# A change to a kernel

A Trainium2 kernel in raw Bass for eight cores. Each change is traced through the code before it is run; then its result is given, and at the end why.

## The inputs

From the reference program:

~~~python
D_MODEL = 1024
BATCH = 1
SEQ = 1024
DEPTH = 1
N_POOL_GROUPS = 4
POOL_WINDOWS = (2, 4, 8, 16)
D_POOL = D_MODEL // 2
POOL_GROUP_DIM = D_POOL // N_POOL_GROUPS
HEAD_DIM = 64
D_ATTN = D_MODEL - D_POOL
N_HEADS = D_ATTN // HEAD_DIM
D_MIX = D_POOL + D_ATTN
D_IN = D_POOL + 3 * D_ATTN
D_FF = ((8 * D_MODEL // 3 + 255) // 256) * 256
CONV_WIDTH = 3
Q_BLOCK = 128
N_MOD = 6
EPS = 1e-6
kernel_name = "hybrid_pool_stickbreaking_convffn_adaln"
_drawn_inputs = setup_inputs
def setup_inputs(seed: int = 0) -> dict:
    key = jax.random.key(seed)
    ks = jax.random.split(key, 20)
    f32 = jnp.float32
    n = lambda k, shape, s: jax.random.normal(k, shape, f32) * s
    return {
        "x": n(ks[0], (BATCH, SEQ, D_MODEL), 1.0),
        "c": n(ks[1], (BATCH, D_MODEL), 1.0),
        "ada_w": n(ks[2], (DEPTH, D_MODEL, N_MOD * D_MODEL), 0.5 * D_MODEL ** -0.5),
        "ada_b": n(ks[3], (DEPTH, N_MOD * D_MODEL), 0.02),
        "norm1_g": 1.0 + n(ks[4], (DEPTH, D_MODEL), 0.05),
        "w_in": n(ks[5], (DEPTH, D_MODEL, D_IN), D_MODEL ** -0.5),
        "pool_w": n(ks[6], (DEPTH, N_POOL_GROUPS, POOL_GROUP_DIM, POOL_GROUP_DIM), POOL_GROUP_DIM ** -0.5),
        "pool_b": n(ks[7], (DEPTH, N_POOL_GROUPS, POOL_GROUP_DIM), 0.02),
        "pool_scale": 1.0 + n(ks[8], (DEPTH, D_POOL), 0.1),
        "q_norm_g": 1.0 + n(ks[9], (DEPTH, HEAD_DIM), 0.05),
        "k_norm_g": 1.0 + n(ks[10], (DEPTH, HEAD_DIM), 0.05),
        "attn_out_g": 1.0 + n(ks[11], (DEPTH, N_HEADS, HEAD_DIM), 0.05),
        "w_out": n(ks[12], (DEPTH, D_MIX, D_MODEL), D_MIX ** -0.5),
        "norm2_g": 1.0 + n(ks[13], (DEPTH, D_MODEL), 0.05),
        "w_up": n(ks[14], (DEPTH, D_MODEL, 2 * D_FF), D_MODEL ** -0.5),
        "conv_w": n(ks[15], (DEPTH, CONV_WIDTH, 2 * D_FF), CONV_WIDTH ** -0.5),
        "conv_b": n(ks[16], (DEPTH, 2 * D_FF), 0.02),
        "w_down": n(ks[17], (DEPTH, D_FF, D_MODEL), D_FF ** -0.5),
    }
def setup_inputs(seed=0):
    import zlib
    import numpy as np
    out = dict(_drawn_inputs(seed))
    spreads = {}
    factors = {'norm1_g': 3.821,
     'pool_b': 8.0,
     'pool_scale': 3.098,
     'q_norm_g': 8.0,
     'k_norm_g': 8.0,
     'attn_out_g': 5.294,
     'norm2_g': 3.852,
     'conv_b': 8.0}
    for name, (base, spread) in spreads.items():
        noise = np.random.default_rng([zlib.crc32(name.encode()), seed]).standard_normal(out[name].shape)
        drawn = base * np.exp(spread * noise) if base else spread * noise
        out[name] = __import__('jax').numpy.asarray(drawn.astype(out[name].dtype))
    for name, factor in factors.items():
        out[name] = (out[name] * factor).astype(out[name].dtype)
    return out
~~~

## The kernel

This version passes the check below. Parts that the changes do not touch are left out, as marked.

~~~python
from contextlib import ExitStack
import numpy as np
import concourse.bass as bass
from concourse import mybir
F32 = mybir.dt.float32
F32R = mybir.dt.float32r
BF16 = mybir.dt.bfloat16
ALU = mybir.AluOpType
ACT = mybir.ActivationFunctionType
AXIS = mybir.AxisListType
P = 128
CORES = 8
S = 1024
D = 1024
KT = D // P
DP = 512
GROUPS = 4
POOL_WINDOWS = (2, 4, 8, 16)
HEADS, HD = 8, 64
PAIRS = HEADS * HD // P
DFF = 2816
FT = DFF // P
NB = S // P
CONV_HALO = 2
HALO = 18
Q = P + CONV_HALO
OWN = P + HALO
QOFF = HALO - CONV_HALO
EPS = 1e-6
MASKED = -1e30
CH = 1024
HALF = 512
UNIT_HEADS = ((0, 3), (3, 6), (6, 8))
UNIT_COLS = tuple((a * Q, b * Q) for a, b in UNIT_HEADS)
NU = len(UNIT_HEADS)
SCALE1, SHIFT1, GATE1, SHIFT2, SCALE2, GATE2 = range(6)
ADA_ORDER = (1, 0, 2, 3, 4, 5)
QUARTERS, GATE2_STEPS = 4, 3
KEYS_FIRST, VALUES_FIRST = (1, 2, 3, 4, 0), 3
EARLY = len(KEYS_FIRST)
X_ORDER = (1, 2, 0, 3, 4, 5, 6, 7)
X_NTH = {b: n + 1 for n, b in enumerate(X_ORDER)}
K_NTH = {b: n + 1 for n, b in enumerate(KEYS_FIRST + (5, 6, 7))}
KBUFS = 5
XBUFS = 5
X_HOME = {**{b: (b, XBUFS + b) for b in range(EARLY)}, 5: (0, 1), 6: (2, 3), 7: (4, XBUFS + 4)}
FILL = [(kind, b, k) for kind, b in (("k", 5), ("v", 5), ("k", 6), ("v", 6), ("k", 7), ("v", 7)) for k in range(KT)]
FILL_TO = {1: (5, 10), 2: (15, 20), 3: (25, 30), 4: (34, 39), 5: (44, 48)}
POOL_IN = 1
DOWN_LAG = 2
SUMS_IN = ((16, 17), (18, 19, 20, 21), (22, 23, 24, 25), (26, 27, 28, 29), (30, 31, 32, 33), (34, 35, 36, 37), (38, 39), ())
OUT_FIRST = 3
KEY_ROWS_IN = ((2,), (3, 4), (5,), (6,), (), (7,), (), ())
VALUE_ROWS_IN = ((0, 1), (2, 3), (4,), (5,), (6,), (7,), (), ())
GATE2_IN = {6: 0, 9: 1, 12: 2, 15: 3}
FIRST = (("c", KT), ("ident", P))
PAR = (("expmask", NB), ("valid", 1), ("ada_b", 5 * KT), ("n1", KT), ("n2", KT), ("pool_b", GROUPS), ("pool_s", GROUPS),
       ("out_g", PAIRS), ("q_g", 1), ("k_g", 1), ("conv_w", 3 * 2 * FT), ("conv_b", 2 * FT))
TAB = (("headavg", P), ("keep", Q), ("invcnt", GROUPS * Q))
TAB2 = (("tri", P), ("mask0", Q), ("mask1", Q))
def columns_of(fields):
    cols, end = {}, 0
    for name, n in fields:
        cols[name] = slice(end, end + n)
        end += n
    return cols, end
FIRST_COL, FIRST_END = columns_of(FIRST)
PAR_COL, PAR_END = columns_of(PAR)
TAB_COL, TAB_END = columns_of(TAB)
# ... lines 70 to 79 left out
        s += ([("x", 7)] if b == 2 else []) + [("ada", n) for n in SUMS_IN[b]]
    s += [("out", m) for m in range(OUT_FIRST)] + [("ada", n) for n in SUMS_IN[6]]
    s += [("out", m) for m in range(OUT_FIRST, KT)]
    for f in range(FT):
        s += [("gate", f), ("val", f), ("down", f)]
        if f % 2 and f < 2 * QUARTERS:
            s += [("gate2", f - 1), ("gate2", f)]
    return s
STREAM = weight_stream()
ROWS_IN = ("x", "xr")
RING0 = 5
RING1 = 16
def hybrid_layer(nc, w, cb, xb, xr, xo, first, par, tab, tab2, g2b, pw, out):
    with ExitStack() as ctx:
        base = (nc.sbuf_base + 31) // 32 * 32
        top = [base]
        def at(name, shape, dt, off):
            return nc.alloc_sbuf_tensor_at(name, shape, dt, offset=off)
        def take(nbytes):
            off = top[0]
            top[0] = (off + nbytes + 31) // 32 * 32
            assert top[0] <= 229368, top[0]
            return off
        def new(name, shape, dt=F32):
            n = 4 if dt != BF16 else 2
            for d in shape[1:]:
                n *= d
            return at(name, shape, dt, take(n))
        first_sb, par_sb, tab_sb = new("first", [P, FIRST_END]), new("params", [P, PAR_END]), new("tables", [P, TAB_END])
        ones = new("ones", [P, P])
        tri, negones = new("tri_r", [P, P], F32R), new("negones", [P, P], F32R)
        zeros_b, ident_b = new("zeros_b", [P, 512], BF16), new("ident_b", [P, P], BF16)
        mask_b = [new(f"mask_b{b}", [P, Q], BF16) for b in range(2)]
        c_act, c_row = new("c_act", [P, KT]), new("c_row", [P, D])
        mod_sum = new("mod_sum", [P, 5 * KT])
        modc = new("modc", [P, 5 * KT])
        gain = new("gain", [P, 2 * KT])
        qk_gain = new("qk_gain", [P, 1])
        x_own = new("x_own", [P, KT, OWN])
        ring = [new(f"ring{j}", [P, CH]) for j in range(RING0)]
        kv_at = take(4 * KT * HALF * 4)
        wk_hi, wk_lo, wv_hi, wv_lo = (at(name, [P, KT, HALF], F32R, kv_at + KT * HALF * 4 * j)
                                      for j, name in enumerate(("wk_hi", "wk_lo", "wv_hi", "wv_lo")))
        ring += [at(f"ring{RING0 + j}", [P, CH], F32, kv_at + 4 * CH * j) for j in range(RING1)]
        x_at = take(2 * XBUFS * KT * P * 4)
        x_buf = lambda name, j, shape, dt, off=0: at(name, shape, dt, x_at + 4 * KT * P * j + off)
        x_hi = [x_buf(f"x_hi{b}", X_HOME[b][0], [P, KT, P], F32R) for b in range(NB)]
        x_lo = [x_buf(f"x_lo{b}", X_HOME[b][1], [P, KT, P], F32R) for b in range(NB)]
        v_rows = [x_buf(f"v_rows{b}", XBUFS + b % 4, [P, HALF], F32, HALF * 4 * (b // 4)) for b in range(NB)]
        h_at = take(4 * KT * OWN)
        h_own, mix = at("h_own", [P, KT, OWN], F32, h_at), at("mix", [P, KT, Q], F32, h_at)
        sq = at("sq", [P, KT, OWN], F32, h_at)
        win_a = at("win_a", [P, GROUPS, OWN], F32, h_at)
        win_b = at("win_b", [P, GROUPS, OWN], F32, h_at + 4 * GROUPS * OWN)
        xss, rstd_x = new("xss", [P, NB]), new("rstd_x", [P, NB])
        shift_b = new("shift_b", [P, 2 * HALF])
        q_pad = new("q_pad", [P, HEADS, Q])
        k_at = take(KBUFS * HALF * 4)
        k_rows = [at(f"k_rows{j}", [P, HALF], F32, k_at + HALF * 4 * j) for j in range(KBUFS)]
        kn_at = take(2 * HALF * 4)
        kn = [at(f"kn{j}", [P, HALF], F32, kn_at + HALF * 4 * j) for j in range(2)]
        ksq = kn
        kT_at = take(2 * HALF * 4)
        kT = [at(f"kT{j}", [P, HALF], F32, kT_at + HALF * 4 * j) for j in range(2)]
        ksum, krstd = new("ksum", [P, HEADS]), new("krstd", [P, HEADS])
        shift_sum = [at("shift_sum_k", [P, HALF], F32, k_at), at("shift_sum_v", [P, HALF], F32, kT_at + HALF * 4)]
        rstd_own = at("rstd_own", [P, OWN], F32, kT_at + HALF * 4)
        tab2_sb = at("tables2", [P, TAB2_END], F32, kn_at + HALF * 4)
        u_cols = new("u_cols", [P, GROUPS, OWN])
        z_at = take(8 * HEADS * Q * 4)
        zbuf = lambda name, j, dt=F32: at(name, [P, HEADS * Q], dt, z_at + HEADS * Q * 4 * j)
        soft, loss, later, attn = zbuf("soft", 0), zbuf("loss", 1), zbuf("later", 2), zbuf("attn", 3)
        loss_hi, loss_lo = zbuf("loss_hi", 4, F32R), zbuf("loss_lo", 5, F32R)
        later_hi, later_lo = zbuf("later_hi", 6, F32R), zbuf("later_lo", 7, F32R)
        ring += [at(f"w_key{j}", [P, CH], F32, z_at + 4 * CH * j) for j in range(KT // 2)]
        ring += [at(f"w_value{j}", [P, CH], F32, z_at + 4 * CH * (KT // 2 + j)) for j in range(KT // 2)]
        qsq = at("qsq", [P, PAIRS * Q], F32, z_at)
        wpool, gate2_b = x_buf("wpool", 0, [P, GROUPS, P], F32), x_buf("gate2_b", 2, [P, D], F32)
        acc = [x_buf(f"gate2_acc{j}", 3, [P, 2, 256], F32, 2048 * j) for j in range(2)]
        osq = x_buf("osq", XBUFS + 4, [P, PAIRS * Q], F32)
        x2T, h2 = zbuf("x2T", 0), zbuf("h2", 1)
        sq2 = zbuf("sq2", 2)
        x2_rows = at("x2_rows", [P, D], F32, z_at + HEADS * Q * 4 * 3)
        out_rows = at("out_rows", [P, D], F32, z_at + HEADS * Q * 4 * 4)
        rstd2 = at("rstd2", [P, Q], F32, z_at + HEADS * Q * 4 * 5)
        wd_hi = [x_buf(f"wd_hi{n}", j, [P, D], F32R) for n, j in enumerate((0, 1, 4))]
        wd_lo = [x_buf(f"wd_lo{n}", XBUFS + j, [P, D], F32R) for n, j in enumerate((0, 1, 4))]
        ffn_at = z_at + HEADS * Q * 4 * 6
        ffn = lambda name, j, n=2, dt=F32: [at(f"{name}{i}", [P, P], dt, ffn_at + 4 * P * (j + i)) for i in range(n)]
        cgate, cval, silu, ff = ffn("cgate", 0), ffn("cval", 2), ffn("silu", 4), ffn("ff", 6)
        ff_hi, ff_lo = ffn("ff_hi", 8, 1 + DOWN_LAG, F32R), ffn("ff_lo", 9 + DOWN_LAG, 1 + DOWN_LAG, F32R)
        ps = ctx.enter_context(nc.psum_tensor("ps", [P, 8, 512], F32))
        KP, VP, KTB, Z0, O0 = 0, 1, 2, 3, 6
        def c_(name, a=0, b=None):
            t, sl = ((par_sb, PAR_COL[name]) if name in PAR_COL else (tab_sb, TAB_COL[name]) if name in TAB_COL else
                     (first_sb, FIRST_COL[name]))
            return t[:, sl.start + a:(sl.stop if b is None else sl.start + b)]
        def bc(ap, shape, axis):
            return ap.unsqueeze(axis).broadcast_to(shape)
        ident, headavg = c_("ident"), c_("headavg")
        def sem(name):
            return ctx.enter_context(nc.semaphore(name))
        s_cb, s_first = sem("c_rows_in"), sem("first_in")
        s_par, s_avg, s_tab, s_tab2 = sem("params_in"), sem("head_average_in"), sem("tables_in"), sem("copied_tables_in")
        s_xo, s_g2b, s_pw, s_out = (sem("x_own_in"), sem("gate2_bias_in"), sem("pool_weights_in"), sem("rows_stored"))
        s_ring = [sem(f"ring_in{j}") for j in range(len(ring))]
        s_fill, s_setup = sem("fills_done"), sem("constants_ready")
        s_cact, s_crow = sem("c_act_ready"), sem("c_row_ready")
        s_adasum, s_g2sum = sem("modulation_summed"), sem("gate2_summed")
        s_gain, s_shift, s_mod, s_g2 = (sem("gain_ready"), sem("shift_ready"), sem("modulation_ready"),
                                        sem("gate2_piece_ready"))
        s_sq, s_ms, s_msread, s_rstd = (sem("own_squares_ready"), sem("own_mean_squares_ready"),
                                        sem("own_mean_squares_read"), sem("own_rstd_ready"))
        s_ownnorm, s_hown = sem("own_x_normed"), sem("h_own_ready")
        s_xhi, s_xlo = sem("x_hi_ready"), sem("x_split")
        s_xsq, s_rstdln, s_rstdx = sem("row_squares_summed"), sem("row_rstd_half"), sem("row_rstd_ready")
        s_wkhi, s_wklo, s_wvhi, s_wvlo = (sem("wk_hi_ready"), sem("wk_split"), sem("wv_hi_ready"), sem("wv_split"))
        s_shk, s_shv = sem("shift_products_k_summed"), sem("shift_products_v_summed")
        s_shps, s_shb = sem("shift_row_in_psum"), sem("shift_row_ready")
        s_qk, s_used = sem("q_products"), sem("u_weights_used")
        s_qsq, s_qms, s_qrstd, s_qpad, s_ucols = (sem("q_squared"), sem("q_mean_squares"), sem("q_rstd"), sem("q_ready"),
                                                  sem("u_ready"))
        s_k, s_v, s_kev, s_vev = sem("k_in_psum"), sem("v_in_psum"), sem("k_rows_ready"), sem("v_rows_ready")
        s_kraw, s_vraw = sem("k_raw_out_of_psum"), sem("v_raw_out_of_psum")
        s_ksq, s_ksum, s_krstd, s_kn = sem("k_squared"), sem("k_square_sums"), sem("k_rstd"), sem("k_normed")
        s_kturn, s_kT = sem("k_turned"), sem("kT_ready")
        s_z, s_abs, s_exp, s_ln, s_loss = (sem("scores_ready"), sem("abs_ready"), sem("exp_ready"), sem("softlog_ready"),
                                           sem("loss_ready"))
        s_losshi, s_losslo, s_laterhi, s_laterlo = (sem("loss_hi_ready"), sem("loss_lo_ready"), sem("later_hi_ready"),
                                                    sem("later_lo_ready"))
        s_later, s_e, s_attn, s_av = sem("later_ready"), sem("exponent_ready"), sem("attn_ready"), sem("attn_used")
        s_pool, s_pooled, s_y, s_mixp = (sem("pool_step"), sem("pooled_ready"), sem("pool_map_in_psum"),
                                         sem("pool_mix_ready"))
        s_osq, s_oms, s_orstd, s_mixo = sem("o_squared"), sem("o_mean_squares"), sem("o_rstd"), sem("o_mix_ready")
        s_proj, s_x2, s_sq2, s_ms2, s_rstd2, s_h2a, s_h2 = (
            sem("out_proj_in_psum"), sem("x2_ready"), sem("x2_squared"), sem("x2_mean_squares"), sem("x2_rstd"),
            sem("h2_scaled"), sem("h2_ready"))
        s_xturn, s_xrows = sem("x2_turned"), sem("x2_rows_ready")
        s_gate, s_val = sem("gate_in_psum"), sem("val_in_psum")
        s_cbase, s_ctap, s_conv = sem("conv_base_ready"), sem("conv_tap_added"), sem("conv_ready")
        s_silu, s_ff, s_ffhi, s_fflo = sem("silu_ready"), sem("ff_ready"), sem("ff_hi_ready"), sem("ff_lo_ready")
        s_wdhi, s_wdlo, s_down = sem("wd_hi_ready"), sem("wd_split"), sem("down_used")
        s_fin, s_rows = sem("ffn_gated"), [sem(f"out_quarter{j}_ready") for j in range(QUARTERS)]
        s_dchain = sem("vector_chain")
        slot_of, fill_of, prev_in = {}, {}, {}
        kv_end = STREAM.index(("out", OUT_FIRST))
        W_SLOT = RING0 + RING1
        fills, holder, n_ring = [0] * len(ring), {}, 0
        for n, chunk in enumerate(STREAM):
            if chunk[0] == "wk":
                j = W_SLOT + chunk[1]
            elif chunk[0] == "wv":
                j = W_SLOT + KT // 2 + chunk[1]
            elif n < kv_end:
                j = n_ring % RING0
                n_ring += 1
            else:
                m = (n - kv_end) % (RING0 + RING1)
                j = RING0 + m if m < RING1 else (n_ring + m - RING1) % RING0
            slot_of[chunk], prev_in[chunk] = j, holder.get(j)
# ... lines 240 to 242 left out
        def arrived(chunk):
            return s_ring[slot_of[chunk]], fill_of[chunk]
# ... lines 245 to 254 left out
        def raw(chunk, k=None):
            t = ring[slot_of[chunk]]
            return t[:, :] if k is None else t[:, P * k:P * k + P]
        def half_of(kind, k):
            return raw((kind, k // 2))[:, HALF * (k % 2):HALF * (k % 2) + HALF]
        def flat(ap):
            return ap.rearrange("p a b -> p (a b)")
        def uc(g):
            return slice(*UNIT_COLS[g])
        def zps(g):
            a, b = UNIT_COLS[g]
            return ps[:, Z0 + g, 0:b - a]
        def k_ps(b):
            return ps[:, (Z0 + 2, VP, O0, O0 + 1, KP)[b] if b < EARLY else KP, :]
        def v_ps(b):
            return ps[:, (VP, O0, O0 + 1, KP)[b] if b < 4 else VP, :]
        def proj_ps(m):
            return ps[:, KP + m // 3, Q * (m % 3):Q * (m % 3) + Q]
        def y_ps(g):
            return ps[:, VP if g < 3 else KP, Q * (g % 3):Q * (g % 3) + Q]
        def quarter(j):
            return slice(256 * j, 256 * j + 256)
        def residual(engine, j):
            cols = quarter(j)
            return engine.tensor_tensor(out_rows[:, cols], out_rows[:, cols], x2_rows[:, cols], ALU.add)
        def x_cols(b):
            if b == 0:
                return x_own[:, :, HALO:], x_hi[0][:, :, :], x_lo[0][:, :, :]
            return raw(("x", b)), flat(x_hi[b][:, :, :]), flat(x_lo[b][:, :, :])
        def up_ps(f, half):
            return ps[:, Z0 + f % 3 if half == 0 else (KTB, O0, O0 + 1)[f % 3], 0:Q]
        gate2_tile = {j: f for f, j in GATE2_IN.items()}
        def gate2_ps(f):
            return ps[:, (KTB, O0, O0 + 1)[f % 3], 256:512]
# ... lines 289 to 329 left out
        def _(pool):
# ... lines 331 to 335 left out
            def chained(ins):
                ins.then_inc(s_pool, 1)
                steps[0] += 1
                pool.wait_ge(s_pool, steps[0])
            def pooling():
# ... lines 341 to 351 left out
                for win, g0 in ((a, 0), (b, 1)):
                    chained(g_.tensor_tensor(win[:, g0::2, QOFF:], win[:, g0::2, QOFF:], inv[:, g0::2, :], ALU.mult))
                    g_.tensor_tensor(u[:, g0::2, QOFF:], win[:, g0::2, QOFF:], u[:, g0::2, QOFF:],
                                     ALU.subtract).then_inc(s_pooled, 1)
            def gate2_sums(j):
                a, summed = acc[j % 2], GATE2_STEPS * j
# ... lines 358 to 385 left out
        def _(act):
# ... lines 387 to 391 left out
            def wk_high(k):
                act.wait_ge(*arrived(("wk", k // 2)))
                act.wait_ge(s_gain, k + 1)
                a_.activation(wk_hi[:, k, :], half_of("wk", k), ACT.Identity, scale=gain[:, k:k + 1]).then_inc(s_wkhi, 1)
            def wv_high(k):
                act.wait_ge(*arrived(("wv", k // 2)))
                a_.activation(wv_hi[:, k, :], half_of("wv", k), ACT.Identity, scale=gain[:, k:k + 1]).then_inc(s_wvhi, 1)
            def x_high(b):
                if b == 0:
# ... lines 401 to 405 left out
                src, hi, _ = x_cols(b)
                a_.activation(hi, src, ACT.Identity).then_inc(s_xhi, 1)
            def own_squares():
                a_.activation(sq[:, :, :], x_own[:, :, :], ACT.Square).then_inc(s_sq, 1)
            def own_rstd():
                act.wait_ge(s_ms, 1)
                a_.activation(rstd_own[:, :], ps[:, KTB, 0:OWN], ACT.Ln, bias=EPS, scale=1.0 / D).then_inc(s_msread, 1)
                act.wait_ge(s_msread, 1)
                a_.activation(rstd_own[:, :], rstd_own[:, :], ACT.Exp, scale=-0.5).then_inc(s_rstd, 1)
            def own_tile(k):
                act.wait_ge(s_ownnorm, 1)
                act.wait_ge(s_shift, k + 1)
                n = KT * SHIFT1 + k
                a_.activation(h_own[:, k, :], h_own[:, k, :], ACT.Identity, scale=gain[:, k:k + 1],
                              bias=modc[:, n:n + 1]).then_inc(s_hown, 1)
            def row_rstd(b):
                act.wait_ge(*arrived(("xr", b)))
                a_.activation(raw(("xr", b)), raw(("xr", b)), ACT.Square, accum_out=xss[:, b:b + 1]).then_inc(s_xsq, 1)
                act.wait_ge(s_xsq, b + 1)
                a_.activation(rstd_x[:, b:b + 1], xss[:, b:b + 1], ACT.Ln, bias=EPS, scale=1.0 / D).then_inc(s_rstdln, 1)
                act.wait_ge(s_rstdln, b + 1)
                a_.activation(rstd_x[:, b:b + 1], rstd_x[:, b:b + 1], ACT.Exp, scale=-0.5).then_inc(s_rstdx, 1)
            def shift_row(half):
                act.wait_ge(s_shps, half + 1)
                a_.activation(shift_b[:, HALF * half:HALF * half + HALF], ps[:, KTB, :], ACT.Identity).then_inc(s_shb, 1)
            def query_squares():
                act.wait_ge(s_qk, KT)
                for bank, n, lo in ((Z0, 3 * Q, 0), (Z0 + 1, Q, 3 * Q)):
                    a_.activation(qsq[:, lo:lo + n], ps[:, bank, 0:n], ACT.Square).then_inc(s_qsq, 1)
            def query_rstd():
                for j, (bank, n, lo) in enumerate(((Z0 + 2, 3 * Q, 0), (KTB, Q, 3 * Q))):
                    act.wait_ge(s_qms, j + 1)
                    a_.activation(qsq[:, lo:lo + n], ps[:, bank, 0:n], ACT.Ln, bias=EPS).then_inc(s_qrstd, 1)
                act.wait_ge(s_qrstd, 2)
                a_.activation(qsq[:, :], qsq[:, :], ACT.Exp, scale=-0.5).then_inc(s_qrstd, 1)
            def pooled_input(j, bank, a, b):
                act.wait_ge(s_used, (3, 4)[j])
                a_.activation(u_cols[:, a:b, :], ps[:, bank, 0:(b - a) * OWN].rearrange("p (g t) -> p g t", t=OWN),
                              ACT.Identity).then_inc(s_ucols, 1)
            def key_raw(b):
                act.wait_ge(s_k, K_NTH[b])
                a_.activation(k_rows[b][:, :], k_ps(b), ACT.Identity).then_inc(s_kraw, 1)
            def value_raw(b):
                act.wait_ge(s_v, b + 1)
                a_.activation(v_rows[b][:, :], v_ps(b), ACT.Identity).then_inc(s_vraw, 1)
            def key_squares(b):
                act.wait_ge(s_kev, b + 1)
                if b == 1:
                    act.wait_ge(s_setup, 6)
                if b >= 2:
                    act.wait_ge(s_kturn, b - 1)
                a_.activation(ksq[b % 2][:, :], k_rows[b % KBUFS][:, :], ACT.Square).then_inc(s_ksq, 1)
            def key_rstd(b):
                act.wait_ge(s_ksum, b + 1)
                if b:
                    act.wait_ge(s_kn, b)
                a_.activation(krstd[:, :], ksum[:, :], ACT.Ln, bias=EPS, scale=1.0 / HD).then_inc(s_krstd, 1)
                act.wait_ge(s_krstd, 2 * b + 1)
                a_.activation(krstd[:, :], krstd[:, :], ACT.Exp, scale=-0.5).then_inc(s_krstd, 1)
            def key_cols(b):
                act.wait_ge(s_kturn, b + 1)
                if b >= 2:
                    act.wait_ge(s_z, NU * (b - 1))
                a_.activation(kT[b % 2][:, :], ps[:, KTB, :], ACT.Identity).then_inc(s_kT, 1)
            def softlog(b):
                for g in range(NU):
                    act.wait_ge(s_z, NU * b + g + 1)
                    if b:
                        act.wait_ge(s_loss, NU * (b - 1) + g + 1)
                    a_.activation(soft[:, uc(g)], zps(g), ACT.Abs).then_inc(s_abs, 1)
                for g in range(NU + 1):
                    if g < NU:
                        act.wait_ge(s_abs, NU * b + g + 1)
                        a_.activation(soft[:, uc(g)], soft[:, uc(g)], ACT.Exp, scale=-1.0).then_inc(s_exp, 1)
                    if g:
                        act.wait_ge(s_exp, NU * b + g)
                        a_.activation(soft[:, uc(g - 1)], soft[:, uc(g - 1)], ACT.Ln, bias=1.0).then_inc(s_ln, 1)
            def loss_high(b):
                for g in range(NU):
                    act.wait_ge(s_loss, NU * b + g + 1)
                    if b:
                        act.wait_ge(s_e, NU * (b - 1) + g + 1)
                    a_.activation(loss_hi[:, uc(g)], loss[:, uc(g)], ACT.Identity).then_inc(s_losshi, 1)
            def weights(b):
                for g in range(NU):
                    act.wait_ge(s_e, NU * b + g + 1)
                    if b:
                        act.wait_ge(s_av, b)
                    a_.activation(attn[:, uc(g)], zps(g), ACT.Exp, bias=c_("expmask", b, b + 1)).then_inc(s_attn, 1)
            def later_high(b):
                for g in range(NU):
                    act.wait_ge(s_later, NU * b + g + 1)
                    act.wait_ge(s_e, NU * b + g + 1)
                    a_.activation(later_hi[:, uc(g)], later[:, uc(g)], ACT.Identity).then_inc(s_laterhi, 1)
            x_high(1)
            wk_high(0)
            x_high(2)
            x_high(0)
            wk_high(1)
            x_high(3)
            wk_high(2)
            own_squares()
            x_high(4)
            for k in range(3, 6):
                wk_high(k)
            own_rstd()
            for k in range(6, KT):
                wk_high(k)
            for k in range(4):
                wv_high(k)
            for b in KEYS_FIRST[:4]:
                key_raw(b)
            for k in range(KT):
                own_tile(k)
                if k < 4:
                    wv_high(4 + k)
            row_rstd(0)
            query_squares()
            shift_row(0)
            value_raw(0)
            key_squares(0)
            row_rstd(1)
            key_rstd(0)
            query_rstd()
            key_cols(0)
            value_raw(1)
            value_raw(2)
            key_squares(1)
            key_rstd(1)
            row_rstd(2)
            for b in range(NB):
                softlog(b)
                loss_high(b)
                if b == 0:
                    shift_row(1)
                    value_raw(3)
                if b + 1 < NB:
                    key_cols(b + 1)
                if b < 3:
                    x_high(b + 5)
                weights(b)
                if b + 1 < NB:
                    later_high(b)
                if b == 0:
                    value_raw(4)
                    pooled_input(0, O0, 0, 3)
                    pooled_input(1, O0 + 1, 3, 4)
                    row_rstd(3)
                    row_rstd(4)
                if b + 2 < NB:
                    key_squares(b + 2)
                    key_rstd(b + 2)
                if b == 1:
                    for n in (5, 6, 7):
                        row_rstd(n)
            act.wait_ge(s_av, NB)
            for j in range(2):
                a_.activation(osq[:, 2 * Q * j:2 * Q * j + 2 * Q], ps[:, O0 + j, 0:2 * Q], ACT.Square).then_inc(s_osq, 1)
            for j in range(2):
                act.wait_ge(s_oms, j + 1)
                sl = osq[:, 2 * Q * j:2 * Q * j + 2 * Q]
                a_.activation(sl, ps[:, Z0 + j, 0:2 * Q], ACT.Ln, bias=EPS).then_inc(s_orstd, 1)
                act.wait_ge(s_orstd, 2 * j + 1)
# ... lines 569 to 579 left out
            for j in range(2):
                act.wait_ge(s_xturn, j + 1)
                a_.activation(x2_rows[:, 512 * j:512 * j + 512], ps[:, O0 + j, :], ACT.Identity).then_inc(s_xrows, 1)
            def conv_base(f, half, src, dst, ready):
                j = FT * half + f
                act.wait_ge(ready, f + 1)
                if f >= 2:
                    act.wait_ge(s_ff, f - 1)
                a_.activation(dst[f % 2][:, :], src[:, CONV_HALO:], ACT.Identity,
                              scale=c_("conv_w", 2 * 2 * FT + j, 2 * 2 * FT + j + 1),
                              bias=c_("conv_b", j, j + 1)).then_inc(s_cbase, 1)
            def ff_high(f):
                act.wait_ge(s_ff, f + 1)
                if f > DOWN_LAG:
                    act.wait_ge(s_down, f - DOWN_LAG)
                a_.activation(ff_hi[f % (DOWN_LAG + 1)][:, :], ff[f % 2][:, :], ACT.Identity).then_inc(s_ffhi, 1)
            for f in range(FT):
                conv_base(f, 0, up_ps(f, 0), cgate, s_gate)
# ... lines 598 to 600 left out
                if f > DOWN_LAG:
                    act.wait_ge(s_down, f - DOWN_LAG)
                a_.activation(wd_hi[f % (DOWN_LAG + 1)][:, :], raw(("down", f)), ACT.Identity).then_inc(s_wdhi, 1)
                act.wait_ge(s_conv, 2 * f + 1)
                a_.activation(silu[f % 2][:, :], cgate[f % 2][:, :], ACT.Silu).then_inc(s_silu, 1)
# ... lines 606 to 608 left out
        def _(dve):
            v_ = nc.vector
            links = [0]
            def chained(ins):
                ins.then_inc(s_dchain, 1)
                links[0] += 1
                dve.wait_ge(s_dchain, links[0])
            def add_bias(which):
                a = KT * which
                return v_.tensor_tensor(modc[:, a:a + KT], mod_sum[:, a:a + KT], c_("ada_b", a, a + KT), ALU.add)
            def ada_sum(n):
                dve.wait_ge(*arrived(("ada", n)))
                src = raw(("ada", n))
                v_.scalar_tensor_tensor(out=src, in0=src, scalar=1.0, in1=c_row[:, :], op0=ALU.mult, op1=ALU.mult,
                                        accum_out=mod_sum[:, n:n + 1]).then_inc(s_adasum, 1)
            def gain_of(k):
                dve.wait_ge(s_adasum, k + 1)
                v_.tensor_scalar(gain[:, k:k + 1], mod_sum[:, k:k + 1], modc[:, k:k + 1], c_("n1", k, k + 1), ALU.add,
                                 ALU.mult).then_inc(s_gain, 1)
            def shift_of(k):
                n = KT * SHIFT1 + k
                dve.wait_ge(s_adasum, n + 1)
                v_.tensor_scalar(modc[:, n:n + 1], mod_sum[:, n:n + 1], c_("ada_b", n, n + 1), None,
                                 ALU.add).then_inc(s_shift, 1)
            def wk_low(k):
                dve.wait_ge(s_wkhi, k + 1)
                v_.scalar_tensor_tensor(out=wk_lo[:, k, :], in0=half_of("wk", k), scalar=gain[:, k:k + 1],
                                        in1=wk_hi[:, k, :].bitcast(F32), op0=ALU.mult,
                                        op1=ALU.subtract).then_inc(s_wklo, 1)
            def wv_low(k):
                dve.wait_ge(s_wvhi, k + 1)
                v_.scalar_tensor_tensor(out=wv_lo[:, k, :], in0=half_of("wv", k), scalar=gain[:, k:k + 1],
                                        in1=wv_hi[:, k, :].bitcast(F32), op0=ALU.mult,
                                        op1=ALU.subtract).then_inc(s_wvlo, 1)
            def x_low(b):
                dve.wait_ge(s_xhi, X_NTH[b])
                src, hi, lo = x_cols(b)
                v_.tensor_tensor(lo, src, hi.bitcast(F32), ALU.subtract).then_inc(s_xlo, 1)
            def shift_product(kind, k):
                n = KT * SHIFT1 + k
# ... lines 649 to 657 left out
            def normed_rows(dst, src, b, cols):
                return v_.scalar_tensor_tensor(out=dst, in0=src, scalar=rstd_x[:, b:b + 1], in1=shift_b[:, cols],
                                               op0=ALU.mult, op1=ALU.add)
# ... lines 661 to 667 left out
                else:
                    dve.wait_ge(s_k, K_NTH[b])
                    if b >= KBUFS:
                        dve.wait_ge(s_kn, b - KBUFS + 1)
                    src = k_ps(b)
                normed_rows(rows, src, b, slice(0, HALF)).then_inc(s_kev, 1)
            def value_rows(b):
                dve.wait_ge(s_rstdx, b + 1)
                dve.wait_ge(s_shb, 2)
                if b < 5:
                    dve.wait_ge(s_vraw, b + 1)
                    src = v_rows[b][:, :]
                else:
                    dve.wait_ge(s_v, b + 1)
                    src = v_ps(b)
                normed_rows(v_rows[b][:, :], src, b, slice(HALF, 2 * HALF)).then_inc(s_vev, 1)
            def key_sums(b):
                dve.wait_ge(s_ksq, b + 1)
                if b:
                    dve.wait_ge(s_krstd, 2 * b)
                v_.tensor_reduce(ksum[:, :], ksq[b % 2][:, :].rearrange("p (h d) -> p h d", d=HD), AXIS.X,
                                 ALU.add).then_inc(s_ksum, 1)
            def key_norm(b):
                dve.wait_ge(s_krstd, 2 * b + 2)
                v_.tensor_tensor(kn[b % 2][:, :].rearrange("p (h d) -> p h d", d=HD),
                                 k_rows[b % KBUFS][:, :].rearrange("p (h d) -> p h d", d=HD),
                                 bc(krstd[:, :], [P, HEADS, HD], 2), ALU.mult).then_inc(s_kn, 1)
            def losses(b):
                for g in range(NU):
                    dve.wait_ge(s_ln, NU * b + g + 1)
                    v_.scalar_tensor_tensor(out=loss[:, uc(g)], in0=zps(g), scalar=0.0, in1=soft[:, uc(g)],
                                            op0=ALU.max, op1=ALU.add).then_inc(s_loss, 1)
            def later_sums(b):
                for g in range(NU):
                    if b:
                        dve.wait_ge(s_laterlo, NU * (b - 1) + g + 1)
                        v_.tensor_tensor(later[:, uc(g)], later[:, uc(g)], loss[:, uc(g)], ALU.add).then_inc(s_later, 1)
                    else:
                        dve.wait_ge(s_loss, g + 1)
                        v_.tensor_copy(later[:, uc(g)], loss[:, uc(g)]).then_inc(s_later, 1)
            def loss_low(b):
                for g in range(NU):
                    dve.wait_ge(s_losshi, NU * b + g + 1)
                    v_.tensor_tensor(loss_lo[:, uc(g)], loss[:, uc(g)], loss_hi[:, uc(g)].bitcast(F32),
                                     ALU.subtract).then_inc(s_losslo, 1)
            def later_low(b):
                for g in range(NU):
                    dve.wait_ge(s_laterhi, NU * b + g + 1)
                    v_.tensor_tensor(later_lo[:, uc(g)], later[:, uc(g)], later_hi[:, uc(g)].bitcast(F32),
                                     ALU.subtract).then_inc(s_laterlo, 1)
            def pool_maps():
                dve.wait_ge(s_y, 1)
                for g in range(GROUPS):
                    v_.tensor_scalar(mix[:, g, :], y_ps(g), c_("pool_b", g, g + 1), c_("pool_s", g, g + 1), ALU.add,
                                     ALU.mult).then_inc(s_mixp, 1)
            def gate2_quarter(j, f):
                cols = quarter(j)
                if j == 0:
                    dve.wait_ge(s_g2b, 16)
                v_.tensor_tensor(gate2_b[:, cols], gate2_ps(f), gate2_b[:, cols], ALU.add).then_inc(s_g2, 1)
            def padded_queries():
                dve.wait_ge(s_qrstd, 3)
                dve.wait_ge(s_setup, 1)
                dve.wait_ge(s_fill, 3)
                for bank, n, m in ((Z0, 3, 0), (Z0 + 1, 1, 3)):
                    for par in range(2):
                        rows = slice(HD * par, HD * par + HD)
                        v_.scalar_tensor_tensor(out=q_pad[rows, 2 * m + par:2 * (m + n):2, :],
                                                in0=ps[rows, bank, 0:n * Q].rearrange("p (m t) -> p m t", t=Q),
                                                scalar=qk_gain[rows, :],
                                                in1=qsq[rows, Q * m:Q * (m + n)].rearrange("p (m t) -> p m t", t=Q),
                                                op0=ALU.mult, op1=ALU.mult).then_inc(s_qpad, 1)
            def scale_of(k):
                ada_sum(k)
                gain_of(k)
# ... lines 743 to 768 left out
            dve.wait_ge(s_fill, 2)
            v_.tensor_scalar(negones[:, :], ones[:, :], -1.0, None, ALU.mult).then_inc(s_setup, 1)
            dve.wait_ge(s_first, 16)
            v_.tensor_copy(ident_b[:, :], ident).then_inc(s_setup, 1)
            for k in range(4):
                wv_low(k)
            shift_product("wk", 0)
            for k in range(1, KT):
                ada_sum(KT + k)
                shift_of(k)
                if k < 5:
                    wv_low(3 + k)
                shift_product("wk", k)
                shift_product("wv", k - 1)
                if k == 5:
                    dve.wait_ge(s_tab2, 16)
                    for b in range(2):
                        v_.tensor_copy(mask_b[b][:, :], tab2_sb[:, TAB2_COL[f"mask{b}"]]).then_inc(s_setup, 1)
                    v_.tensor_copy(tri[:, :], tab2_sb[:, TAB2_COL["tri"]]).then_inc(s_setup, 1)
            shift_product("wv", KT - 1)
            key_rows(0)
            key_sums(0)
            key_rows(1)
            key_norm(0)
            padded_queries()
            key_sums(1)
            key_norm(1)
            for b in range(NB):
                if b == 6:
                    pool_maps()
                losses(b)
                loss_low(b)
                if b + 1 < NB:
                    later_sums(b)
                sums = SUMS_IN[b]
                if b != 3:
                    for n in KEY_ROWS_IN[b]:
                        key_rows(n)
                if b < 5:
                    value_rows(VALUE_ROWS_IN[b][0])
                if b < 3:
                    x_low(b + 5)
                if b + 2 < NB:
                    key_sums(b + 2)
                for n in sums[:1]:
                    ada_sum(n)
                if b + 1 < NB:
                    later_low(b)
                if b < 2:
                    value_rows(VALUE_ROWS_IN[b][1])
                if b + 2 < NB:
                    key_norm(b + 2)
                for n in sums[1:-1]:
                    ada_sum(n)
                if b == 3:
                    key_rows(6)
                for n in sums[1:][-1:]:
                    ada_sum(n)
                if b == 5:
                    value_rows(7)
            dve.wait_ge(s_adasum, 5 * KT)
            dve.wait_ge(s_osq, 1)
# ... lines 831 to 846 left out
            def shifted(k):
                sl = slice(Q * k, Q * k + Q)
                dve.wait_ge(s_h2a, k + 1)
                col = KT * SHIFT2 + k
                v_.scalar_tensor_tensor(out=h2[:, sl], in0=h2[:, sl], scalar=modc[:, col:col + 1], in1=c_("keep"),
                                        op0=ALU.add, op1=ALU.mult).then_inc(s_h2, 1)
# ... lines 853 to 874 left out
            def ff_low(f):
                dve.wait_ge(s_ffhi, f + 1)
                j = f % (DOWN_LAG + 1)
                if f > DOWN_LAG:
                    dve.wait_ge(s_down, f - DOWN_LAG)
                v_.tensor_tensor(ff_lo[j][:, :], ff[f % 2][:, :], ff_hi[j][:, :].bitcast(F32),
                                 ALU.subtract).then_inc(s_fflo, 1)
            for f in range(FT):
                taps(f, 0, cgate)
# ... lines 884 to 887 left out
                v_.tensor_tensor(wd_lo[j][:, :], raw(("down", f)), wd_hi[j][:, :].bitcast(F32),
                                 ALU.subtract).then_inc(s_wdlo, 1)
                taps(f, 1, cval)
                dve.wait_ge(s_silu, f + 1)
# ... lines 892 to 898 left out
            def gated(j):
                h, lo = divmod(256 * j, 512)
                dve.wait_ge(s_down, FT + h)
                v_.tensor_tensor(out_rows[:, quarter(j)], ps[:, KP + h, lo:lo + 256], gate2_b[:, quarter(j)],
                                 ALU.mult).then_inc(s_fin, 1)
# ... lines 904 to 912 left out
        def _(pe):
            t_ = nc.tensor
            def zero(bank, n):
                return t_.matmul(ps[:, bank, 0:n], zeros_b[:, 0:P], zeros_b[:, 0:n], start=True, stop=True)
            def add(dst, lhsT, rhs):
                return t_.matmul(dst, lhsT, rhs, start=False, stop=True, skip_group_check=True)
            def own_mean_squares():
                pe.wait_ge(s_fill, 2)
                pe.wait_ge(s_sq, 1)
                for k in range(KT):
                    mm = t_.matmul(ps[:, KTB, 0:OWN], ones[:, :], sq[:, k, :], start=(k == 0), stop=(k == KT - 1))
                mm.then_inc(s_ms, 1)
            def gate2_rows(j, f):
                pe.wait_ge(s_g2sum, GATE2_STEPS * (j + 1))
                return t_.matmul(gate2_ps(f), ones[:, :], acc[j % 2][:, 0, :], start=True, stop=True, skip_group_check=True)
            def column_tile(dst, chunk, moving):
                pe.wait_ge(*arrived(chunk))
                for k in range(KT):
                    mm = t_.matmul(dst, raw(chunk, k), moving(k), start=(k == 0), stop=(k == KT - 1))
                return mm
            def pooled_input(g):
                dst = ps[:, O0 + g // 3, OWN * (g % 3):OWN * (g % 3) + OWN]
                column_tile(dst, ("u", g), lambda k: h_own[:, k, :]).then_inc(s_used, 1)
            def products(b, k, dst, w_hi, w_lo):
                hi, lo = x_hi[b][:, k, :], x_lo[b][:, k, :]
                t_.matmul(dst, hi, w_hi[:, k, :], start=(k == 0), stop=False)
                t_.matmul(dst, hi, w_lo[:, k, :], start=False, stop=False)
                return t_.matmul(dst, lo, w_hi[:, k, :], start=False, stop=(k == KT - 1))
# ... lines 941 to 949 left out
            def values(b, k):
                pe.wait_ge(s_wvlo, k + 1)
                if k == 0:
                    pe.wait_ge(s_xlo, X_NTH[b])
                    pe.wait_ge(*((s_kraw, b + 1) if b < 4 else (s_vraw, 1) if b == 4 else (s_vraw, 5) if b == 5 else (s_vev, b)))
                mm = products(b, k, v_ps(b), wv_hi, wv_lo)
                if k == KT - 1:
                    mm.then_inc(s_v, 1)
            def fill(steps):
                for kind, b, k in steps:
                    (keys if kind == "k" else values)(b, k)
            def queries(k):
                pe.wait_ge(s_hown, k + 1)
                pe.wait_ge(*arrived(("q", k // 2)))
                for m in range(PAIRS):
                    mm = add(ps[:, Z0 + m // 3, Q * (m % 3):Q * (m % 3) + Q], half_of("q", k)[:, P * m:P * m + P],
                             h_own[:, k, QOFF:])
                mm.then_inc(s_qk, 1)
            def shift_row(half):
                pe.wait_ge(*((s_shk, s_shv)[half], KT))
                pe.wait_ge(*((s_msread, s_kT)[half], 1))
                t_.matmul(ps[:, KTB, :], ones[:, :], shift_sum[half][:, :], start=True, stop=True).then_inc(s_shps, 1)
            def query_means():
                pe.wait_ge(s_avg, 16)
                for j, (dst, n, lo) in enumerate(((Z0 + 2, 3 * Q, 0), (KTB, Q, 3 * Q))):
                    pe.wait_ge(s_qsq, j + 1)
                    pe.wait_ge(*((s_kev, 1) if j == 0 else (s_shb, 1)))
                    t_.matmul(ps[:, dst, 0:n], headavg, qsq[:, lo:lo + n], start=True, stop=True).then_inc(s_qms, 1)
            def turn_keys(b):
                pe.wait_ge(s_kn, b + 1)
                if b == 0:
                    pe.wait_ge(s_qrstd, 2)
                    pe.wait_ge(s_first, 16)
                elif b == 1:
                    pe.wait_ge(s_shb, 2)
                else:
                    pe.wait_ge(s_kT, b)
                for p in range(PAIRS):
                    mm = t_.transpose(ps[:, KTB, P * p:P * p + P], kn[b % 2][:, P * p:P * p + P], ident)
                mm.then_inc(s_kturn, 1)
            def scores(b):
                pe.wait_ge(s_kT, b + 1)
                for g, (h0, h1) in enumerate(UNIT_HEADS):
                    if b:
                        pe.wait_ge(s_attn, NU * (b - 1) + g + 1)
                    for h in range(h0, h1):
                        z = ps[:, Z0 + g, Q * (h - h0):Q * (h - h0) + Q]
                        keys_of = kT[b % 2][:, P * (h // 2):P * (h // 2) + P]
                        mm = t_.matmul(z, keys_of, q_pad[:, h, :], start=(h == h0), stop=True, skip_group_check=True)
                        if b < 2:
                            mm = add(z, ident_b[:, :], mask_b[b][:, :])
                    mm.then_inc(s_z, 1)
            def exponents(b):
                for g in range(NU):
                    pe.wait_ge(s_losshi, NU * b + g + 1)
                    add(zps(g), tri[:, :], loss_hi[:, uc(g)])
                    if b:
                        pe.wait_ge(s_laterlo, NU * (b - 1) + g + 1)
                        add(zps(g), negones[:, :], later_hi[:, uc(g)])
                        add(zps(g), negones[:, :], later_lo[:, uc(g)])
                for g in range(NU):
                    pe.wait_ge(s_losslo, NU * b + g + 1)
                    add(zps(g), tri[:, :], loss_lo[:, uc(g)]).then_inc(s_e, 1)
            def outputs(b):
                pe.wait_ge(s_vev, b + 1)
                pe.wait_ge(s_attn, NU * b + NU)
                for h in range(HEADS):
                    p, rows = h // 2, slice(HD * (h % 2), HD * (h % 2) + HD)
                    mm = add(ps[rows, O0 + p // 2, Q * (p % 2):Q * (p % 2) + Q], v_rows[b][:, HD * h:HD * h + HD],
                             attn[:, Q * h:Q * h + Q])
                mm.then_inc(s_av, 1)
            def project(m, es):
                if 0 in es:
                    pe.wait_ge(*arrived(("out", m)))
                for e in es:
                    mm = add(proj_ps(m), raw(("out", m), e), mix[:, e, :])
                return mm
            pe.wait_ge(s_fill, 1)
            zero(Z0, 3 * Q)
            zero(Z0 + 1, Q)
            for k in range(2):
                for b in (1, 2, 0):
                    keys(b, k)
            for k in range(2):
                keys(3, k)
            for b in (1, 2, 0, 3):
                keys(b, 2)
            for k in range(3):
                keys(4, k)
            own_mean_squares()
            for k in range(3, KT):
                for b in KEYS_FIRST:
                    keys(b, k)
# ... lines 1043 to 1163 left out
def tiles(a, k):
    return np.ascontiguousarray(a.reshape(k, P, -1).transpose(1, 0, 2))
def lay_out(i):
# ... lines 1167 to 1188 left out
    fill = {
        "tri": np.where(r >= r.T, -1.0, 0.0), "headavg": (r // HD == r.T // HD) / float(HD),
        "mask0": np.where(r + CONV_HALO >= t, MASKED, 0.0), "mask1": np.where(r >= P - CONV_HALO + t, MASKED, 0.0),
        "ada_b": np.concatenate([col(ada_b[v]) for v in ADA_ORDER[:5]], 1),
        "n1": col(i["norm1_g"]), "n2": col(i["norm2_g"]), "pool_b": col(i["pool_b"]), "pool_s": col(i["pool_scale"]),
        "out_g": col(i["attn_out_g"]), "q_g": np.tile(np.asarray(i["q_norm_g"])[0], 2)[:, None],
        "k_g": np.tile(np.asarray(i["k_norm_g"])[0], 2)[:, None], "conv_w": col(i["conv_w"]), "conv_b": col(i["conv_b"]),
# ... lines 1196 to 1218 left out
def build_program(nc):
    n_w = sum(c[0] not in ROWS_IN for c in STREAM)
    shapes = {"w": (n_w, P, CH), "cb": (P, D), "xb": (NB - 1, P, CH), "xr": (NB, P, D), "xo": (P, KT, OWN),
              "first": (P, FIRST_END), "par": (P, PAR_END), "tab": (P, TAB_END), "tab2": (P, TAB2_END), "g2b": (P, D), "pw": (P, GROUPS, P)}
    aps = [nc.dram_tensor(name, shape, F32, kind="ExternalInput").ap() for name, shape in shapes.items()]
    out = nc.dram_tensor("rows", (P, D), F32, kind="ExternalOutput").ap()
    hybrid_layer(nc, *aps, out)
# ... lines 1226 to 1240 left out
~~~

## The check

Each version is built for the chip and then run in the instruction-level simulator with its race detector on. The run must end, and the outputs must be finite and agree with the reference within bounds. A version can fail by a data race, a semaphore race, a deadlock, NaN or inf, wrong values, a read of memory that it has not written, or a refusal by the build. The simulator fills memory that was never written with NaN and refuses most reads of bytes that still belong to an earlier tile.

## Change 1, to the kernel above

~~~diff
--- before.py
+++ after.py
@@ -107,7 +107,7 @@
             return at(name, shape, dt, take(n))
         first_sb, par_sb, tab_sb = new("first", [P, FIRST_END]), new("params", [P, PAR_END]), new("tables", [P, TAB_END])
         ones = new("ones", [P, P])
-        tri, negones = new("tri_r", [P, P], F32R), new("negones", [P, P], F32R)
+        tri, negones = new("tri", [P, P]), new("negones", [P, P], F32R)
         zeros_b, ident_b = new("zeros_b", [P, 512], BF16), new("ident_b", [P, P], BF16)
         mask_b = [new(f"mask_b{b}", [P, Q], BF16) for b in range(2)]
         c_act, c_row = new("c_act", [P, KT]), new("c_row", [P, D])
@@ -149,7 +149,6 @@
         z_at = take(8 * HEADS * Q * 4)
         zbuf = lambda name, j, dt=F32: at(name, [P, HEADS * Q], dt, z_at + HEADS * Q * 4 * j)
         soft, loss, later, attn = zbuf("soft", 0), zbuf("loss", 1), zbuf("later", 2), zbuf("attn", 3)
-        loss_hi, loss_lo = zbuf("loss_hi", 4, F32R), zbuf("loss_lo", 5, F32R)
         later_hi, later_lo = zbuf("later_hi", 6, F32R), zbuf("later_lo", 7, F32R)
         ring += [at(f"w_key{j}", [P, CH], F32, z_at + 4 * CH * j) for j in range(KT // 2)]
         ring += [at(f"w_value{j}", [P, CH], F32, z_at + 4 * CH * (KT // 2 + j)) for j in range(KT // 2)]
@@ -205,8 +204,7 @@
         s_kturn, s_kT = sem("k_turned"), sem("kT_ready")
         s_z, s_abs, s_exp, s_ln, s_loss = (sem("scores_ready"), sem("abs_ready"), sem("exp_ready"), sem("softlog_ready"),
                                            sem("loss_ready"))
-        s_losshi, s_losslo, s_laterhi, s_laterlo = (sem("loss_hi_ready"), sem("loss_lo_ready"), sem("later_hi_ready"),
-                                                    sem("later_lo_ready"))
+        s_laterhi, s_laterlo = sem("later_hi_ready"), sem("later_lo_ready")
         s_later, s_e, s_attn, s_av = sem("later_ready"), sem("exponent_ready"), sem("attn_ready"), sem("attn_used")
         s_pool, s_pooled, s_y, s_mixp = (sem("pool_step"), sem("pooled_ready"), sem("pool_map_in_psum"),
                                          sem("pool_mix_ready"))
@@ -480,12 +478,6 @@
                     if g:
                         act.wait_ge(s_exp, NU * b + g)
                         a_.activation(soft[:, uc(g - 1)], soft[:, uc(g - 1)], ACT.Ln, bias=1.0).then_inc(s_ln, 1)
-            def loss_high(b):
-                for g in range(NU):
-                    act.wait_ge(s_loss, NU * b + g + 1)
-                    if b:
-                        act.wait_ge(s_e, NU * (b - 1) + g + 1)
-                    a_.activation(loss_hi[:, uc(g)], loss[:, uc(g)], ACT.Identity).then_inc(s_losshi, 1)
             def weights(b):
                 for g in range(NU):
                     act.wait_ge(s_e, NU * b + g + 1)
@@ -535,7 +527,6 @@
             row_rstd(2)
             for b in range(NB):
                 softlog(b)
-                loss_high(b)
                 if b == 0:
                     shift_row(1)
                     value_raw(3)
@@ -695,6 +686,8 @@
             def losses(b):
                 for g in range(NU):
                     dve.wait_ge(s_ln, NU * b + g + 1)
+                    if b:
+                        dve.wait_ge(s_e, NU * (b - 1) + g + 1)
                     v_.scalar_tensor_tensor(out=loss[:, uc(g)], in0=zps(g), scalar=0.0, in1=soft[:, uc(g)],
                                             op0=ALU.max, op1=ALU.add).then_inc(s_loss, 1)
             def later_sums(b):
@@ -705,11 +698,6 @@
                     else:
                         dve.wait_ge(s_loss, g + 1)
                         v_.tensor_copy(later[:, uc(g)], loss[:, uc(g)]).then_inc(s_later, 1)
-            def loss_low(b):
-                for g in range(NU):
-                    dve.wait_ge(s_losshi, NU * b + g + 1)
-                    v_.tensor_tensor(loss_lo[:, uc(g)], loss[:, uc(g)], loss_hi[:, uc(g)].bitcast(F32),
-                                     ALU.subtract).then_inc(s_losslo, 1)
             def later_low(b):
                 for g in range(NU):
                     dve.wait_ge(s_laterhi, NU * b + g + 1)
@@ -797,7 +785,6 @@
                 if b == 6:
                     pool_maps()
                 losses(b)
-                loss_low(b)
                 if b + 1 < NB:
                     later_sums(b)
                 sums = SUMS_IN[b]
@@ -1001,15 +988,12 @@
                     mm.then_inc(s_z, 1)
             def exponents(b):
                 for g in range(NU):
-                    pe.wait_ge(s_losshi, NU * b + g + 1)
-                    add(zps(g), tri[:, :], loss_hi[:, uc(g)])
                     if b:
                         pe.wait_ge(s_laterlo, NU * (b - 1) + g + 1)
                         add(zps(g), negones[:, :], later_hi[:, uc(g)])
                         add(zps(g), negones[:, :], later_lo[:, uc(g)])
-                for g in range(NU):
-                    pe.wait_ge(s_losslo, NU * b + g + 1)
-                    add(zps(g), tri[:, :], loss_lo[:, uc(g)]).then_inc(s_e, 1)
+                    pe.wait_ge(s_loss, NU * b + g + 1)
+                    add(zps(g), tri[:, :], loss[:, uc(g)]).then_inc(s_e, 1)
             def outputs(b):
                 pe.wait_ge(s_vev, b + 1)
                 pe.wait_ge(s_attn, NU * b + NU)
~~~

### Trace

1. The hunks, in order.
 - Hunk 1: `tri` becomes a plain F32 tensor [128,128], no longer F32R; `negones` stays F32R. The size is the same.
 - Hunk 2: `loss_hi` and `loss_lo` (z slots 4 and 5) are no longer declared.
 - Hunk 3: semaphores `s_losshi` and `s_losslo` are removed.
 - Hunks 4 and 5: ACT's `loss_high` and its call are removed.
 - Hunk 6: DVE's `losses(b)` gains a wait on `s_e` for b > 0.
 - Hunks 7 and 8: DVE's `loss_low` and its call are removed.
 - Hunk 9: PE's `exponents(b)` becomes one loop. For b > 0 it adds the two `later` products first, then waits on `s_loss`, then adds `tri` times `loss`. The banks are Z0+g = 3, 4, 5.

2. Space and declarations. `new` takes 4 bytes per element for F32 and for F32R, so `tri` still takes 512 bytes per partition. The z region is still `take(8 * HEADS * Q * 4)`, eight slots of 4160 bytes. Slots 4 and 5 keep their other names (`out_rows`, `rstd2`, the end of the `w_value` ring buffers). No address moves. No printed line still uses a removed name.

3. Operands. Both operands of the new `add(zps(g), tri[:, :], loss[:, uc(g)])` are F32. The unit widths are 390, 390 and 260, since Q = 130, all below 512 columns and inside one bank. The kernel already runs plain F32 matmuls such as `ones` by `sq`. `tri` is written by `v_.tensor_copy(tri[:, :], ...)` under the same name, behind `s_tab2`. DVE issues that copy, counted by `s_setup`, before any `losses`. Does PE still learn that `tri` is complete? ACT's `key_squares(1)` waits `s_setup` at 6, and ACT does this before `softlog(0)`. `softlog` raises `s_ln`, `losses(0)` waits for it, and PE waits for `s_loss`. The chain is complete. Precision is not reduced: the full F32 loss replaces a hi/lo pair.

4. Could the wait added to `losses` deadlock? For b = 1, g = 0 it asks `s_e` ≥ 1, for g = 2 `s_e` ≥ 3; for b = 7, g = 2 it asks 21. Those increments come from `exponents(b-1)`, which needs `s_loss` of b-1 and `s_laterlo` of b-2, both issued earlier on DVE. Also, `s_ln` for b already follows `s_z` for b, which follows `s_attn` of b-1, which follows `s_e` of b-1. No cycle appears. The new wait protects PE's read of `loss` from the next overwrite.

5. Waits that went away. `loss_high` held `act.wait_ge(s_loss, NU*b+g+1)`; its increment `s_losshi` gated both PE's first addition into bank Z0+g and DVE's `loss_low`. Two orders therefore hung on it: PE after the loss's read of the scores, and DVE's later reads of `loss` after its own writes. Each is tested below.

6. First order: does PE still wait for the score readers before adding into the bank? For b = 0 the `if b:` block is skipped and PE waits `s_loss` ≥ 1, 2, 3 before its additions. `s_loss` follows DVE's read of `zps(g)`, and that follows `s_ln`, hence ACT's Abs read. That trip closes.

7. The trip b = 1, g = 0. The lines are now `pe.wait_ge(s_laterlo, 1)`, then `add(zps(0), negones, later_hi)`, then `add(zps(0), negones, later_lo)`, and only then `pe.wait_ge(s_loss, 4)`. `s_laterlo` = 1 comes from `later_low(0)`. DVE issues that in the body of b = 0, before `losses(1)`. It says nothing about the scores of block 1. Those scores are put in bank 3 by `scores(1)`, which raises `s_z` to 4. Two readers follow: ACT's `a_.activation(soft[:, uc(g)], zps(g), ACT.Abs)` after `s_z` ≥ 4, and DVE's `losses(1)` with `in0=zps(g)` after `s_ln` ≥ 4. PE's two writes wait for neither.

8. Could another wait of `exponents` close it? For g = 1 PE waits `s_laterlo` ≥ 2, then `s_loss` ≥ 5 after its two writes into bank 4. The preceding `s_loss` ≥ 4 covers only group 0's loss. For g = 2 the wait in force before the writes to bank 5 is `s_loss` ≥ 5, again one short of the 6 needed. So each group in this function writes ahead of its own loss. At b = 4, g = 0 the waits are `s_laterlo` ≥ 10 and then `s_loss` ≥ 13 after the writes; `s_loss` = 12 belongs to block 3. At b = 7, g = 0 they are 19 and, too late, 22.

9. PE's main loop between `scores` and `exponents` is left out, and it places fill work and other steps there. Unseen waits in it could order some trips. The wait that stood inside `exponents` itself is gone for every b from 1 to 7, and the fill only goes up to b = 5. Unless an unseen wait covers `s_loss`, PE writes a bank that ACT and DVE read at the same time. The Trainium skill's page on PSUM says two engines on one bank and quadrant at once collide, readers getting wrong data. The values would also be wrong: Abs and max would see scores minus the later sum.

10. Second order: DVE's reads of `loss` after its own writes. In the body of b = 1, DVE issues `losses(1)` for g = 0, 1, 2, then `later_sums(1)`. Its lines for b > 0 are `dve.wait_ge(s_laterlo, NU * (b - 1) + g + 1)` followed by `tensor_tensor(later, later, loss, ALU.add)`. The waits are 1, 2, 3, all on block 0. No wait on `s_loss` ≥ 4, 5, 6 comes in between. Formerly `loss_low(1)` stood there and waited `s_losshi` ≥ 4, 5, 6, which followed ACT's wait on `s_loss`. The b = 0 branch keeps its own `dve.wait_ge(s_loss, g + 1)`.

11. Does queue order close it? The Trainium skill's Vector engine page says the DRAIN does not make a same-engine read after write safe, and that the semaphore is what removes the hazard. It also reports that one intervening op removed the stale read in its measurement; here two ops intervene. That makes stale bytes unlikely, yet it is no semaphore order, so a race checker can report it. These lines are fully printed and run for b = 1 to 6. No unseen PE wait can repair them, because the missing order is on DVE's own stream.

12. Remaining places. `later` is overwritten only after `s_laterlo`, which follows ACT's read through `s_laterhi`. `later_hi` is overwritten after `s_e` of block b, and `s_e` follows PE's reads of it, since the last addition of each group carries the increment. `soft` is rewritten after `s_loss` of b-1. These close.

13. Weighing. The DVE read of `loss` with no wait on its write is missing on every schedule from b = 1, and the PE write into the score bank ahead of its ACT and DVE readers is missing inside `exponents` from b = 1. Both are unordered accesses to the same memory, and the PE one also brings wrong scores. Wrong values rank behind, as the race would be reported first. The forecast is a data race.

Verdict before the run: it fails with a data race (chance of passing: 3 in 100).

### Result

The version failed with a data race.

~~~text
RaceCondition: Single-core race (core 0)
READ(loss_141) without proper synchronization with prior op WRITE(loss_141) which is DVE instruction #105, but this READ is only synchronized with DVE instructions through #99.
Prior Instruction I-1703 : DVE TensorScalarPtr wait:S[exponent_ready]>=1 out=[dt.float32@loss_141_set:[[1040, 128], [1, 390]]] in=[dt.float32@ps_set+1536:[[4096, 128], [1, 390]], 0, dt.float32@soft_140_set:[[1040, 128], [1, 390]]] op0=AluOpType.max reverse0=False op1=AluOpType.add reverse1=False apply_transpose=False is_tensor_scalar_addr=False is_scalar_tensor_tensor=True is_tensor_tensor_scan=False negate_second_output=False  update:S[loss_ready]++1
Current Instruction I-1711 : DVE TensorTensor wait:S[later_lo_ready]>=1 out=[dt.float32@later_142_set:[[1040, 128], [1, 390]]] in=[dt.float32@later_142_set:[[1040, 128], [1, 390]], dt.float32@loss_141_set:[[1040, 128], [1, 390]]] op=AluOpType.add  update:S[later_ready]++1
~~~

## Trying a fix

Step 10 found this read: `later_sums(1)` (I-1711) waits only `later_lo_ready` ≥ 1, while `losses(1)` (I-1703) wrote `loss_141` as DVE #105; DVE is known complete through #99. Step 7's early PE additions share the cause, the lost `loss_high` wait, and are mended too.

~~~diff
--- before.py
+++ after.py
@@ -695,4 +695,5 @@
                     if b:
                         dve.wait_ge(s_laterlo, NU * (b - 1) + g + 1)
+                        dve.wait_ge(s_loss, NU * b + g + 1)
                         v_.tensor_tensor(later[:, uc(g)], later[:, uc(g)], loss[:, uc(g)], ALU.add).then_inc(s_later, 1)
                     else:
@@ -989,9 +990,9 @@
             def exponents(b):
                 for g in range(NU):
+                    pe.wait_ge(s_loss, NU * b + g + 1)
                     if b:
                         pe.wait_ge(s_laterlo, NU * (b - 1) + g + 1)
                         add(zps(g), negones[:, :], later_hi[:, uc(g)])
                         add(zps(g), negones[:, :], later_lo[:, uc(g)])
-                    pe.wait_ge(s_loss, NU * b + g + 1)
                     add(zps(g), tri[:, :], loss[:, uc(g)]).then_inc(s_e, 1)
             def outputs(b):
~~~

DVE now waits for its own write of each group before `later_sums` reads it, and PE waits for both score readers before any addition. At b = 1 both ask `s_loss` for 4, 5, 6, which `losses(1)` raises from work issued earlier, so no cycle forms. No space or semaphore is added. The remaining risk is a left-out line that leaned on `s_losshi` or `s_losslo` for order; that looks small. Chance of passing: 88 in 100.

The patched version passed the check.

The run confirms that the two waits together pass; the patched version was not run on a chip. The patch cures the reported read. The PE hunk was never tested alone, so it is not proven necessary. "share the cause" is inexact: change 1 also placed `pe.wait_ge(s_loss, ...)` behind the `later` additions. No sound overlap is given up, because an addition into a bank may not run ahead of the `losses` step that still reads its scores; the plain F32 product stays.

## Why change 1 failed

Queue order does not make a same-engine read after write safe; a wait on the write's completion does. The message shows the checker asking for it, and the skill's Vector engine page states it. Before the change, `loss_low`'s wait on `s_losshi` carried that order, through ACT's wait on `s_loss`.

For the reported pair, two DVE ops intervene, and the page measured one as removing staleness, so harm on a chip is unlikely, but no chip run tested it. Unless a left-out wait orders them, the early PE additions could harm a chip by a PSUM collision, or by changing the scores before they are read.

The trace in hindsight. The forecast was right, and steps 10 and 11 reached the reported pair.

Step 2 is false in "the end of the `w_value` ring buffers". Those buffers occupy bytes 16384 to 32768 of the z region and slots 4 and 5 occupy 16640 to 24960, so the slots meet the first three `w_value` buffers. Nothing follows from it.

The result settles the doubt whether two intervening ops satisfy the checker: they do not. The PE fault of steps 7 to 9 rested partly on the left-out main loop and stays open, since the failing run stopped at the DVE pair and no run tested the PE lines alone. The patched version does not have it, because its `s_loss` wait comes first.

To carry over. When a change deletes a helper that ran between a write and a later read on the same engine, check whether the helper's wait carried their only completion order. When it also reorders PSUM additions, check that the wait for the bank's readers still precedes the first addition.
